# A change to a kernel

A Trainium2 kernel in raw Bass. Each change is traced through the code before it is run; then its result is given, and at the end why.

## The inputs

From the reference program:

~~~python
D_MODEL = 1024
BATCH = 1
SEQ = 512
DEPTH = 1
N_HEADS_NSA = 8
HEAD_DIM = 64
N_KV_GROUPS = 2
HPG = N_HEADS_NSA // N_KV_GROUPS
CMP_BLOCK = 32
CMP_STRIDE = 16
CMP_HIDDEN = 128
SEL_BLOCK = 64
N_SELECT = 16
WINDOW = 512
Q_BLOCK = 128
NSA_W = N_HEADS_NSA * HEAD_DIM
GMLP_WIDTH = 512
GMLP_GROUPS = 4
GMLP_CHUNK = 128
GMLP_GROUP_DIM = GMLP_WIDTH // GMLP_GROUPS
MEM_TOKENS = 256
MEM_HEADS = 4
MEM_HEAD_DIM = 128
MEM_W = MEM_HEADS * MEM_HEAD_DIM
D_FF = -(-8 * D_MODEL // (3 * 256)) * 256
KV_W = 2 * N_KV_GROUPS * HEAD_DIM
GATE_W = 3 * N_HEADS_NSA
IN_W = NSA_W + 3 * KV_W + 2 * GMLP_WIDTH + GATE_W
SPLITS = [NSA_W, NSA_W + KV_W, NSA_W + 2 * KV_W, NSA_W + 3 * KV_W, NSA_W + 3 * KV_W + 2 * GMLP_WIDTH]
EPS = 1e-6
NEG = -1e30
FORCE_SCORE = 1e6
kernel_name = "nsa_gmlp_griffin_gated_hybrid"
_drawn_inputs = setup_inputs
def setup_inputs(seed: int = 0) -> dict:
    key = jax.random.key(seed)
    ks = iter(jax.random.split(key, 40))
    L = DEPTH
    def w(shape, fan_in):
        return jax.random.normal(next(ks), shape, jnp.float32) * fan_in ** -0.5
    def gain(shape):
        return 1.0 + 0.02 * jax.random.normal(next(ks), shape, jnp.float32)
    def small(shape, s):
        return s * jax.random.normal(next(ks), shape, jnp.float32)
    return {
        "x": jax.random.normal(next(ks), (BATCH, SEQ, D_MODEL), jnp.float32),
        "mem": jax.random.normal(next(ks), (BATCH, MEM_TOKENS, D_MODEL), jnp.float32),
        "norm_mix": gain((L, D_MODEL)),
        "w_in": w((L, D_MODEL, IN_W), D_MODEL),
        "w_cmp_k1": w((L, CMP_BLOCK * HEAD_DIM, CMP_HIDDEN), CMP_BLOCK * HEAD_DIM),
        "w_cmp_k2": w((L, CMP_HIDDEN, HEAD_DIM), CMP_HIDDEN),
        "w_cmp_v1": w((L, CMP_BLOCK * HEAD_DIM, CMP_HIDDEN), CMP_BLOCK * HEAD_DIM),
        "w_cmp_v2": w((L, CMP_HIDDEN, HEAD_DIM), CMP_HIDDEN),
        "pe_cmp_k": small((L, CMP_BLOCK, HEAD_DIM), 0.1),
        "pe_cmp_v": small((L, CMP_BLOCK, HEAD_DIM), 0.1),
        "ln_sgu": gain((L, GMLP_WIDTH)),
        "w_spatial": w((L, GMLP_GROUPS, GMLP_CHUNK, GMLP_CHUNK), GMLP_CHUNK),
        "b_spatial": 1.0 + small((L, GMLP_GROUPS, GMLP_CHUNK), 0.1),
        "w_proj_a": w((L, NSA_W, D_MODEL), NSA_W),
        "w_proj_b": w((L, GMLP_WIDTH, D_MODEL), GMLP_WIDTH),
        "w_merge": w((L, D_MODEL, 2 * D_MODEL), D_MODEL),
        "b_merge": small((L, 2 * D_MODEL), 0.1),
        "w_out": w((L, D_MODEL, D_MODEL), D_MODEL),
        "norm_mem_q": gain((L, D_MODEL)),
        "norm_mem_kv": gain((L, D_MODEL)),
        "w_mq": w((L, D_MODEL, MEM_W), D_MODEL),
        "w_mkv": w((L, D_MODEL, 2 * MEM_W), D_MODEL),
        "w_mo": w((L, MEM_W, D_MODEL), MEM_W),
        "norm_ffn": gain((L, D_MODEL)),
        "w_gate_up": w((L, D_MODEL, 2 * D_FF), D_MODEL),
        "w_down": w((L, D_FF, D_MODEL), D_FF),
        "norm_final": gain((D_MODEL,)),
    }
def setup_inputs(seed=0):
    import zlib
    import numpy as np
    out = dict(_drawn_inputs(seed))
    spreads = {}
    factors = {'norm_mix': 4.487,
     'pe_cmp_k': 8.0,
     'pe_cmp_v': 3.872,
     'ln_sgu': 8.0,
     'b_merge': 3.118,
     'norm_mem_q': 8.0,
     'norm_mem_kv': 8.0,
     'norm_ffn': 12.814,
     'norm_final': 7.881}
    for name, (base, spread) in spreads.items():
        noise = np.random.default_rng([zlib.crc32(name.encode()), seed]).standard_normal(out[name].shape)
        drawn = base * np.exp(spread * noise) if base else spread * noise
        out[name] = __import__('jax').numpy.asarray(drawn.astype(out[name].dtype))
    for name, factor in factors.items():
        out[name] = (out[name] * factor).astype(out[name].dtype)
    return out
~~~

## The kernel

This version passes the check below. Parts that the changes do not touch are left out, as marked.

~~~python
from contextlib import ExitStack
import numpy as np
P = 128
T = 512
D = 1024
KT = D // P
TB = T // P
HD = 64
PAIRS = 4
NCMP = 31
CJ = 16
MEM = 256
MB = MEM // P
MH = 4
# ... lines 15 to 66 stand in the diff
def unit_off(qb):
    return P * qb * (qb + 1) // 2
def row_off(kb):
# ... lines 70 to 73 left out
class Steps:
    def __init__(self):
        self.base, self.k, self.turn = 0, 0, None
    def add(self):
# ... lines 78 to 86 left out
def build(nc, wpk, xT, memT, w1d, cst, bsp, out):
# ... lines 88 to 90 left out
    ALU, ACT, AX = mybir.AluOpType, mybir.ActivationFunctionType, mybir.AxisListType.X
    with ExitStack() as ctx:
# ... lines 93 to 95 left out
        def at(name, off, shape, dt=F32):
            n = int(np.prod(shape[1:]))
            assert off + n <= total, (name, off + n)
            return nc.alloc_sbuf_tensor_at(name, shape, dt, offset=base + 4 * off)
        def sem(name):
            return ctx.enter_context(nc.semaphore(name))
# ... lines 102 to 107 left out
        XH = at("x_hi", o, [P, KT, T], F32R)
        OUTT = at("out_t", o, [P, KT, T])
        o += KT * T
        XL = at("x_lo", o, [P, KT, T], F32R)
        o += KT * T
        CST = at("cst", o, [P, NCOL])
        o += NCOL
        ONES = at("ones", o, [P, P]); o += P
        RS = at("rs", o, [P, T]); o += T
        RSM = at("rs_mem", o, [P, MEM]); o += MEM
        ACC = at("acc", o, [P, T]); o += T
        SQ = at("sq", o, [P, 2, T]); o += 2 * T
        Z = at("z", o, [P, 4, T]); o += 4 * T
# ... lines 121 to 134 left out
        H = at("h", z0, [P, KT, T])
        U = at("u", z0, [P, 4, T])
        VT = at("v_tok", z0 + 2048, [P, TB, T])
        MK = at("mk", z0 + 4096, [P, MH, MEM])
        MV = at("mv", z0 + 5120, [P, MB, MH * P])
# ... lines 140 to 157 left out
        HZ = at("hz", z + 17216, [P, 2, 4 * NCMP])
        PP = at("pp", z + 13632, [P, 2, 1280])
        PT = at("pt", z + 16192, [P, 2, 1280])
# ... lines 161 to 170 stand in the diff
        MXL = at("mix_lo", z + 16384, [P, KT, T], F32R)
        HQ = at("hq", z + 20480, [P, 2, T])
        HH = at("hid_hi", z, [P, FT, T], F32R)
        HL = at("hid_lo", z + FT * T, [P, FT, T], F32R)
        def cc(name, a=0, b=None):
            c, w = COL[name]
            return CST[:, c + a:c + (w if b is None else b)]
        IDENT = cc("ident")
        LB = [ctx.enter_context(nc.psum_tensor(f"lin{i}", [P, T], F32)) for i in range(2)]
        SB = [ctx.enter_context(nc.psum_tensor(f"score{i}", [P, T], F32)) for i in range(3)]
        RB = [ctx.enter_context(nc.psum_tensor(f"turn{i}", [P, T], F32)) for i in range(2)]
        OB = ctx.enter_context(nc.psum_tensor("heads", [P, T], F32))
        w_loaded = [sem(f"w_loaded{s}") for s in range(SLOTS)]
        hi_ready = sem("hi_ready")
# ... lines 185 to 194 stand in the diff
        rms_ready = sem("rms_ready")
        panel_half = sem("panel_half")
        panel_free = sem("panel_free")
        s_done, s_free = sem("s_done"), sem("s_free")
        r_done, r_free = sem("r_done"), sem("r_free")
        o_done, o_free = sem("o_done"), sem("o_free")
# ... lines 201 to 211 left out
        mix_ready, mixhi_ready, mixlo_ready = sem("mix_ready"), sem("mixhi_ready"), sem("mixlo_ready")
        act_tanh = sem("act_tanh")
        hid_ready, hidhi_ready, hidlo_ready = sem("hid_ready"), sem("hidhi_ready"), sem("hidlo_ready")
# ... lines 215 to 239 left out
        def _(pool):
            pool.memset(ONES[:, :], 1.0 / D).then_inc(ones_ready, 1)
            pool.memset(PCT[:, :, :], 0.0).then_inc(ones_ready, 1)
            def split(i, s):
                pool.wait_ge(hi_ready, i + 1)
                pool.tensor_tensor(WL[:, s, :, :], WRAW[:, s, :, :], WH[:, s, :, :].bitcast(F32),
                                   ALU.subtract).then_inc(lo_ready, 1)
            with pool.Fori(0, NCHUNK // SLOTS) as g:
                for s in range(SLOTS):
                    split(g * SLOTS + s, s)
            for i in range(NCHUNK // SLOTS * SLOTS, NCHUNK):
# ... lines 251 to 260 stand in the diff
                s = i % SLOTS if s is None else s
                act.wait_ge(w_loaded[s], 16 * (i // SLOTS + 1) if turn is None else turn)
                act.activation(WH[:, s, :, :], WRAW[:, s, :, :], ACT.Copy).then_inc(hi_ready, 1)
# ... lines 264 to 300 stand in the diff
            act.activation(HZ[:, 1, :], HZ[:, 1, :], ACT.Tanh, scale=GC).then_inc(gelu_tanh, 1)
            def turned_values(n, off):
                act.wait_ge(r_done, n + 1)
# ... lines 304 to 307 left out
                ins.then_inc(r_free, 1)
            def keys_hi(off, width):
                act.activation(KH[:, :, off:off + width], KR[:, :, off:off + width], ACT.Copy).then_inc(keyhi_ready, 1)
# ... lines 311 to 327 stand in the diff
                def ahead(k):
                    i = C_ATT + k + 3
                    w_hi(i, i % SLOTS, (i // SLOTS + 1) * 16 + c * 16)
                def exps(u):
                    for qb in range(TB):
                        act.wait_ge(s_free, fil + (2 + 4 * u + qb + 1))
# ... lines 334 to 339 left out
                def turned(u):
                    for f in range(3):
                        k = 2 + 3 * u + f + (2 if u >= 2 else 0)
                        act.wait_ge(r_done, tur + (k + 1))
                        bank = RB[(R_ATT + k) % 2]
# ... lines 345 to 414 left out
            for half in range(2):
                for k in range(4):
                    n = 4 * half + k
                    act.wait_ge(mix_ready, n + 1)
                    act.activation(MXH[:, n, :], Z[:, 2 * (k % 2), :], ACT.Copy, scale=0.5).then_inc(mixhi_ready, 1)
                    w_hi(C_MRG + (4 if half == 0 else 16) + k + 3)
# ... lines 421 to 434 stand in the diff
                                   scale=CST[:, bass.ds(n + COL["gq"][0], 1)]).then_inc(xhi_ready, 1)
# ... lines 436 to 441 stand in the diff
                    if qb % 2 == 0:
                        act.wait_ge(p_max, 2 * n + qb // 2 + 1)
                    j = 4 * (n % 2) + qb
                    bank = SB[(F_CROSS + 2 * n + qb // 2) % 3]
                    ins = act.activation(P2[:, n % 2, qb, :], bank[:, (qb % 2) * MEM:(qb % 2 + 1) * MEM], ACT.Exp,
                                         bias=MN[:, j:j + 1], scale=-1.0, accum_out=DEN[:, j:j + 1])
                    if qb % 2:
# ... lines 449 to 466 stand in the diff
                n = k
                act.wait_ge(h_ready, KT + n + 1)
                act.activation(XH[:, n, :], H[:, n, :], ACT.Copy, scale=cc("gf", n, n + 1)).then_inc(xhi_ready, 1)
                act.wait_ge(acc_ready, 2 * KT + n - 1)
                act.activation(SQ[:, k % 2, :], H[:, n, :], ACT.Square).then_inc(sq_ready, 1)
# ... lines 472 to 474 left out
            with act.Fori(0, FT // 2) as r:
                for k in range(2):
# ... lines 477 to 483 left out
                    act.activation(HH[:, bass.ds(j, 1), :].rearrange("p a n -> p (a n)"), Z[:, 2 * k, :], ACT.Copy,
                                   scale=0.5).then_inc(hidhi_ready, 1)
# ... lines 486 to 494 left out
        def _(dve):
# ... lines 496 to 498 left out
            def x_lo(n, gain, count):
                dve.wait_ge(xhi_ready, count + 1)
                dve.scalar_tensor_tensor(XL[:, n, :], H[:, n, :], gain, XH[:, n, :].bitcast(F32),
                                         ALU.mult, ALU.subtract).then_inc(xlo_ready, 1)
            def add_square(count, first, k2):
                dve.wait_ge(sq_ready, count + 1)
                if first:
                    dve.tensor_copy(ACC[:, :], SQ[:, k2, :]).then_inc(acc_ready, 1)
                else:
                    dve.wait_ge(acc_ready, count)
                    dve.tensor_tensor(ACC[:, :], ACC[:, :], SQ[:, k2, :], ALU.add).then_inc(acc_ready, 1)
            def inverse(n_root, dst):
                dve.wait_ge(rms_ready, n_root)
                dve.reciprocal(dst, dst).then_inc(s_free, 1)
            def times_rms(p, dst, w=T, rs=None, lo=0, hi=P, dlo=None):
# ... lines 514 to 543 stand in the diff
            for s in range(2):
# ... lines 545 to 550 stand in the diff
                        for a in range(2):
                            src = KC[g * HD:(g + 1) * HD, s, :].rearrange(
# ... lines 553 to 557 left out
            def keys_in(p, off):
# ... lines 559 to 563 left out
                ins.then_inc(panel_free, 1)
            def keys_lo(n, off, width):
                dve.wait_ge(keyhi_ready, n)
                dve.tensor_tensor(KL[:, :, off:off + width], KR[:, :, off:off + width],
# ... lines 568 to 575 stand in the diff
            dve.tensor_scalar(HZ[:, 1, :], HZ[:, 1, :], GA, 1.0, ALU.mult, ALU.add).then_inc(dve_step, st.add())
            chain()
            dve.tensor_tensor(HZ[:, 1, :], HZ[:, 1, :], HZ[:, 0, :], ALU.mult).then_inc(gelu_arg, 1)
            dve.wait_ge(gelu_tanh, 1)
            dve.scalar_tensor_tensor(HZ[:, 1, :], HZ[:, 1, :], 1.0, HZ[:, 0, :], ALU.add, ALU.mult).then_inc(gelu_done, 1)
# ... lines 581 to 596 left out
            with dve.Fori(0, PAIRS) as c:
# ... lines 598 to 657 left out
                    dve.tensor_tensor(RC[:, e, :], RC[:, e, :], cc("valid"), ALU.mult).then_inc(dve_step, st.add())
# ... lines 659 to 675 left out
                dve.scalar_tensor_tensor(Z[:, 3, :], Z[:, 3, :], 1.0, Z[:, 2, :], ALU.add, ALU.mult).then_inc(gelu_done, 1)
                dve.wait_ge(chunk_used, C_ATT + 4 + c * 4)
                times_rms(P_ATT + 3, SIG[:, bass.ds(c, 1), :].rearrange("p a n -> p (a n)")).then_inc(panel_free, 1)
                weigh(3)
                dve.wait_ge(onhi_ready, c + 1)
                dve.tensor_tensor(ONL[:, bass.ds(c, 1), :].rearrange("p a n -> p (a n)"), OB[:, :],
# ... lines 682 to 688 stand in the diff
            chain()
            for b in range(TB):
# ... lines 691 to 693 left out
            dve.reciprocal(LS[:, :], LS[:, :]).then_inc(dve_step, st.add())
# ... lines 695 to 737 left out
            def clear_sum():
                dve.memset(ACC[:, :], 0.0).then_inc(dve_step, st.add())
# ... lines 740 to 745 stand in the diff
                    hn = H[:, bass.ds(n, 1), :].rearrange("p a n -> p (a n)")
                    dve.wait_ge(chunk_used, n + (C_OUT + 1))
                    dve.tensor_tensor(hn, hn, LB[(P_OUT + k) % 2][:, :], ALU.add).then_inc(h_ready, 1)
                    dve.wait_ge(h_ready, n + 1)
                    dve.wait_ge(xhi_ready, n + (KT + 1))
                    dve.scalar_tensor_tensor(XL[:, bass.ds(n, 1), :].rearrange("p a n -> p (a n)"), hn,
                                             CST[:, bass.ds(n + COL["gq"][0], 1)],
                                             XH[:, bass.ds(n, 1), :].rearrange("p a n -> p (a n)").bitcast(F32),
                                             ALU.mult, ALU.subtract).then_inc(xlo_ready, 1)
# ... lines 755 to 766 stand in the diff
                    dve.wait_ge(s_done, k + 1)
                    j = 4 * (n % 2) + 2 * f
                    dve.tensor_reduce(MN[:, j:j + 2], SB[k % 3][:, :].rearrange("p (b m) -> p b m", b=2), AX,
                                      ALU.min).then_inc(p_max, 1)
            def cross_weigh(n):
                dve.wait_ge(s_free, F_CROSS + 2 * n + 2)
                j = 4 * (n % 2)
                dve.reciprocal(RD[:, j:j + 4], DEN[:, j:j + 4]).then_inc(dve_step, st.add())
                chain()
                for qb in range(TB):
                    ins = dve.tensor_scalar(P2[:, n % 2, qb, :], P2[:, n % 2, qb, :], RD[:, j + qb:j + qb + 1], None, ALU.mult)
                ins.then_inc(p_ready, 1)
# ... lines 779 to 792 stand in the diff
                if n % 2 == 0:
                    dve.wait_ge(panel_half, KT + n // 2 + 1)
                else:
                    dve.wait_ge(chunk_used, C_MO + n // 2 + 1)
                dve.tensor_tensor(H[:, n, :], H[:, n, :], LB[(P_MO + n) % 2][:, :], ALU.add).then_inc(h_ready, 1)
                dve.wait_ge(xhi_ready, 2 * KT + n + 1)
                dve.scalar_tensor_tensor(XL[:, n, :], H[:, n, :], cc("gf", n, n + 1), XH[:, n, :].bitcast(F32),
                                         ALU.mult, ALU.subtract).then_inc(xlo_ready, 1)
# ... lines 801 to 830 left out
            for n in range(KT):
                dve.scalar_tensor_tensor(OUTT[:, n, :], H[:, n, :], cc("gfin", n, n + 1), RS[:, :],
                                         ALU.mult, ALU.mult).then_inc(out_ready, 1)
        @block.tensor
        def _(pe):
            def bank_free(p):
                q = p - 2
                if q < 0:
# ... lines 839 to 864 stand in the diff
                if s is not None:
                    pe.wait_ge(s, v)
            X = [(k, XH[:, k, :], XL[:, k, :]) for k in range(KT)]
            def s_bank(n, turn=None):
                if n >= 3:
                    pe.wait_ge(s_free, n - 2 if turn is None else turn * F_PAIR + (n - 2))
                return SB[n % 3]
            def r_bank(n, turn=None):
                if n >= 2:
                    pe.wait_ge(r_free, n - 1 if turn is None else turn * R_PAIR + (n - 1))
                return RB[n % 2]
# ... lines 876 to 903 stand in the diff
                for b in range(TB):
                    ins = pe.transpose(bank[:, b * P:(b + 1) * P], Z[:, z, b * P:(b + 1) * P], IDENT)
                ins.then_inc(r_done, 1)
# ... lines 907 to 917 stand in the diff
                        for u in range(CJ):
                            ins = pe.matmul(bank[:, s * 2 * NCMP:(s + 1) * 2 * NCMP], W1[:, s, u, :], G[:, s, u, :],
                                            start=u == 0, stop=u == CJ - 1)
                    ins.then_inc(s_done, 1)
                if j == 4:
                    turn_values(R_SLC, C_IN + 3, 2)
                    pe.wait_ge(gelu_done, 1)
                    bank = s_bank(F_CMP)
# ... lines 926 to 933 left out
            bank = r_bank(R_GATE)
# ... lines 935 to 938 left out
            with pe.Fori(0, PAIRS) as c:
# ... lines 940 to 950 left out
                def scores(u, qb):
                    bank = s_bank(F_ATT + 2 + 4 * u + qb, c)
                    w = (qb + 1) * P
                    query_key(bank[:, 0:w], u // 2, qb, (KS, KW)[u % 2], w).then_inc(s_done, 1)
                def turn(u, f):
                    bank = r_bank(R_ATT + turn_fill(u, f), c)
# ... lines 957 to 977 left out
                for e in range(2):
                    pe.wait_ge(q_ready, c * 2 + (e + 1))
                    bank = s_bank(F_ATT + e, c)
# ... lines 981 to 1020 left out
                for m in range(2):
                    bank = r_bank(R_ATT + 8 + m, c)
# ... lines 1023 to 1042 left out
            for k in range(4):
                x_panel(C_MRG + k, P_MRG + k)
                if k == 1:
                    pe.wait_ge(vn_ready, TB)
                    for g in range(4):
                        bank = s_bank(F_SGU + g)
                        ws, _ = COL["ws"]
# ... lines 1050 to 1056 left out
                two_panels(n)
            for k in range(8):
                x_panel(C_MRG + 8 + k, P_MRG + 12 + k)
# ... lines 1060 to 1071 stand in the diff
                        qb = 2 * f + b
                        ins = pe.matmul(bank[:, b * MEM:(b + 1) * MEM], HQ[:, n % 2, qb * P:(qb + 1) * P], MK[:, n, :],
                                        start=True, stop=True)
                    ins.then_inc(s_done, 1)
# ... lines 1076 to 1122 stand in the diff
                free(P_GU + j)
                panel(C_GU + j, (P_GU + j) % 2, X)
            with pe.Fori(1, FT // 2) as r:
# ... lines 1126 to 1143 stand in the diff
def kernel(**inputs):
    import concourse.bacc as bacc
    from concourse import mybir
# ... lines 1147 to 1155 left out
    mrg, mkv = tiles(f["w_merge"][0]), tiles(f["w_mkv"][0])
    pa, pb = tiles(f["w_proj_a"][0]), tiles(f["w_proj_b"][0])
    wo, mq, mo = tiles(f["w_out"][0]), tiles(f["w_mq"][0]), tiles(f["w_mo"][0])
    gu, dn = tiles(f["w_gate_up"][0]), tiles(f["w_down"][0])
    pack = np.zeros((NCHUNK, P, KT, P), w_in.dtype)
    at = 0
    def put(x, u0=0):
# ... lines 1163 to 1170 stand in the diff
    for c in range(PAIRS):
        put(win[c])
        put(win[10 + c])
        put(win[14 + c])
        put(mrg[c])
    for half in range(2):
# ... lines 1177 to 1179 left out
        for n in range(4 * half, 4 * half + 4):
            put(mrg[KT + n])
        for n in range(4 * half, 4 * half + 4):
            pack[at, :, 0:4] = pa[n]
# ... lines 1184 to 1191 stand in the diff
    for j in range(FT):
        put(gu[j])
        put(gu[FT + j])
# ... lines 1195 to 1198 left out
    cst = np.zeros((P, NCOL), w_in.dtype)
# ... lines 1200 to 1204 left out
    col("gmix", by_tile(f["norm_mix"][0]))
    col("gmem", by_tile(f["norm_mem_kv"][0]))
    col("gq", by_tile(f["norm_mem_q"][0]))
    col("gf", by_tile(f["norm_ffn"][0]))
    col("gfin", by_tile(f["norm_final"]))
    col("bm", by_tile(f["b_merge"][0]))
    col("lng", by_tile(f["ln_sgu"][0]))
# ... lines 1212 to 1245 left out
~~~

## The check

Each version is built for the chip and then run in the instruction-level simulator with its race detector on. The run must end, and the outputs must be finite and agree with the reference within bounds. A version can fail by a data race, a semaphore race, a deadlock, NaN or inf, wrong values, a read of memory that it has not written, or a refusal by the build. The simulator fills memory that was never written with NaN and refuses most reads of bytes that still belong to an earlier tile.

## Change 1, to the kernel above

~~~diff
--- before.py
+++ after.py
@@ -15,52 +15,55 @@
 FT = 2816 // P
 SLOTS = 4
 CW = KT * P
-C_MEM, N_MEM = 0, 8
-C_IN = C_MEM + N_MEM
-N_IN = 7
+C_IN, N_IN = 0, 7
 C_ATT = C_IN + N_IN
 N_ATT = 4 * PAIRS
 C_MRG = C_ATT + N_ATT
 N_MRG = 20
 C_OUT = C_MRG + N_MRG
-C_MQ = C_OUT + KT
-C_MO = C_MQ + MH
+CROSS = ("k0", "k1", "q0", "v0", "q1", "v1", "k2", "q2", "v2", "k3", "q3", "v3")
+C_X = C_OUT + KT
+C_MO = C_X + len(CROSS)
 C_GU = C_MO + KT // 2
 C_DN = C_GU + 2 * FT
 NCHUNK = C_DN + 3 * KT
 P_ATT = C_ATT
 P_MRG = C_MRG
 P_OUT = P_MRG + 28
-P_MQ = P_OUT + KT
-P_MO = P_MQ + MH
+P_X = P_OUT + KT
+P_MO = P_X + len(CROSS)
 P_GU = P_MO + KT
 P_DN = P_GU + 2 * FT
 C_AB = [C_MRG + 4 + n for n in range(4)] + [C_MRG + 16 + n for n in range(4)]
 P_AB = [P_MRG + 4 + 2 * n for n in range(4)] + [P_MRG + 20 + 2 * n for n in range(4)]
-FREE_MQ = P_OUT
-FREE_GU = FREE_MQ + MH
-F_MEMRMS, F_XRMS, F_HID, F_CMP = 0, 1, 2, 3
-F_ATT, F_PAIR = 4, 18
+FREE_X = P_OUT
+FREE_GU = FREE_X + len(CROSS)
+F_XRMS, F_HID, F_CMP = 0, 1, 2
+F_ATT, F_PAIR = 3, 18
 F_SGU = F_ATT + F_PAIR * PAIRS
-F_QRMS = F_SGU + 4
+F_MEMRMS = F_SGU + 4
+F_QRMS = F_MEMRMS + 1
 F_CROSS = F_QRMS + 1
 F_FRMS = F_CROSS + 2 * MH
 F_ORMS = F_FRMS + 1
-R_MEM, R_SLC, R_WIN, R_GATE = 0, 4, 5, 6
-R_ATT, R_PAIR = 7, 16
-R_CROSS = R_ATT + R_PAIR * PAIRS
+R_SLC, R_WIN, R_GATE = 0, 1, 2
+R_ATT, R_PAIR = 3, 16
+R_X = R_ATT + R_PAIR * PAIRS
+R_VT = [R_X + n for n in (0, 5, 6, 9)]
+R_CT = [R_X + n for n in (1, 3, 7, 10)]
 KS, KW, KC_ = 0, T, 2 * T
 KEYW = KC_ + 32
 VS, VW, VC_ = 0, 256, 512
 KVW = VC_ + HD
-_cols = [("gmix", KT), ("gmem", KT), ("gq", KT), ("gf", KT), ("gfin", KT), ("bm", 2 * KT), ("lng", 4),
-         ("slope", 8), ("valid", TB), ("eps", 1), ("eps4", 1), ("w2k", P), ("w2v", HD), ("pe", 64),
+_cols = [("gmix", KT), ("eps", 1), ("eps4", 1), ("gmem", KT), ("gq", KT), ("gf", KT), ("gfin", KT),
+         ("bm", 2 * KT), ("lng", 4), ("slope", 8), ("valid", TB), ("w2k", P), ("w2v", HD), ("pe", 64),
          ("ident", P), ("tri", P), ("tab", 640), ("ws", 4 * P)]
 COL, NCOL = {}, 0
 for _n, _w in _cols:
     COL[_n] = (NCOL, _w)
     NCOL += _w
 NCOL += -NCOL % 8
+FEW = COL["w2k"][0]
 MASKED = 1e32
 SC_MEM = float(P) ** -0.5
 GC, GA = 0.7978845608028654, 0.044715
@@ -161,10 +164,11 @@
         PC = at("pc", z + 18752, [P, 2, TB, 32])
         PCT = at("pct", z + 19008, [P, 2, T])
         DN = at("dn", z + 20032, [P, 2, 640])
-        MRAW = at("mem_raw", z + 8192, [P, KT, MEM])
-        MSQ = at("mem_sq", z + 10240, [P, KT, MEM])
-        MHH = at("mem_hi", z + 13600, [P, KT, MEM], F32R)
-        MHL = at("mem_lo", z + 15648, [P, KT, MEM], F32R)
+        MRAW = at("mem_raw", z + 20480, [P, KT, MEM])
+        MSQ = at("mem_sq", z + 4096, [P, KT, MEM])
+        MSUM = at("mem_sum", z + 6144, [P, MEM])
+        MHH = at("mem_hi", z + 8192, [P, KT, MEM], F32R)
+        MHL = at("mem_lo", z + 10240, [P, KT, MEM], F32R)
         OSH = at("os_hi", z + 8192, [P, 4, T], F32R)
         OSL = at("os_lo", z + 10240, [P, 4, T], F32R)
         MXH = at("mix_hi", z + 12288, [P, KT, T], F32R)
@@ -185,10 +189,12 @@
         lo_ready = sem("lo_ready")
         chunk_used = sem("chunk_used")
         cst_loaded, mem_loaded = sem("cst_loaded"), sem("mem_loaded")
-        x_loaded = [sem("x_loaded0"), sem("x_loaded1")]
+        tables_loaded = sem("tables_loaded")
+        x_loaded = [sem(f"x_loaded{m}") for m in range(KT // 2)]
         w1_loaded, bsp_loaded, h_loaded = sem("w1_loaded"), sem("bsp_loaded"), sem("h_loaded")
         ones_ready = sem("ones_ready")
         memhi_ready, memlo_ready, memsq_ready = sem("memhi_ready"), sem("memlo_ready"), sem("memsq_ready")
+        memsum_ready = sem("memsum_ready")
         xhi_ready, xlo_ready = sem("xhi_ready"), sem("xlo_ready")
         sq_ready, acc_ready = sem("sq_ready"), sem("acc_ready")
         h_ready = sem("h_ready")
@@ -251,10 +257,10 @@
                 split(i, i % SLOTS)
         @block.scalar
         def _(act):
-            act.dma_start(CST[:, :], cst).then_inc(cst_loaded, 16)
-            act.dma_start(MRAW[:, :, :], memT).then_inc(mem_loaded, 16)
-            for m in range(2):
-                act.dma_start(H[:, 4 * m:4 * m + 4, :], xT[:, 4 * m:4 * m + 4, :]).then_inc(x_loaded[m], 16)
+            act.dma_start(CST[:, 0:FEW], cst[:, 0:FEW]).then_inc(cst_loaded, 16)
+            for m in range(KT // 2):
+                act.dma_start(H[:, 2 * m:2 * m + 2, :], xT[:, 2 * m:2 * m + 2, :]).then_inc(x_loaded[m], 16)
+            act.dma_start(CST[:, FEW:NCOL], cst[:, FEW:NCOL]).then_inc(tables_loaded, 16)
             act.dma_start(W1[:, :, :, :], w1d).then_inc(w1_loaded, 16)
             act.dma_start(BB[:, :, :], bsp.partition_broadcast(P)).then_inc(bsp_loaded, 16)
             def w_hi(i, s=None, turn=None):
@@ -264,37 +270,25 @@
             def root(n, width, eps_bank, dst):
                 act.wait_ge(s_done, n + 1)
                 act.activation(dst, eps_bank[:, 0:width], ACT.Sqrt, bias=cc("eps")).then_inc(rms_ready, 1)
-            def x_tile(n, gain, count):
-                act.activation(XH[:, n, :], H[:, n, :], ACT.Copy, scale=gain).then_inc(xhi_ready, 1)
-                if count >= 2:
-                    act.wait_ge(acc_ready, count - 1)
-                act.activation(SQ[:, count % 2, :], H[:, n, :], ACT.Square).then_inc(sq_ready, 1)
+            def square(n):
+                if n >= 2:
+                    act.wait_ge(acc_ready, n - 1)
+                act.activation(SQ[:, n % 2, :], H[:, n, :], ACT.Square).then_inc(sq_ready, 1)
             w_hi(0)
             act.wait_ge(cst_loaded, 16)
-            act.wait_ge(mem_loaded, 16)
-            for k in range(KT):
-                act.activation(MHH[:, k, :], MRAW[:, k, :], ACT.Copy, scale=cc("gmem", k, k + 1)).then_inc(memhi_ready, 1)
-            w_hi(1)
-            act.activation(MSQ[:, :, :], MRAW[:, :, :], ACT.Square).then_inc(memsq_ready, 1)
+            for n in range(KT):
+                act.wait_ge(x_loaded[n // 2], 16)
+                act.activation(XH[:, n, :], H[:, n, :], ACT.Copy, scale=cc("gmix", n, n + 1)).then_inc(xhi_ready, 1)
+                if n == 3:
+                    w_hi(1)
+                if n >= 4:
+                    square(n - 4)
             w_hi(2)
-            root(F_MEMRMS, MEM, SB[F_MEMRMS % 3], RSM[:, :])
-            for i in range(N_MEM):
-                w_hi(i + 3)
-                act.wait_ge(x_loaded[i // 4], 16)
-                x_tile(i, cc("gmix", i, i + 1), i)
-                if i > 4:
-                    n = i - 5
-                    act.wait_ge(r_done, R_MEM + n + 1)
-                    act.activation(MV[:, :, n * P:(n + 1) * P], RB[(R_MEM + n) % 2][:, 0:MEM].rearrange(
-                        "p (b c) -> p b c", b=MB), ACT.Copy).then_inc(r_free, 1)
-            w_hi(11)
-            act.wait_ge(r_done, R_MEM + 4)
-            act.activation(MV[:, :, 3 * P:4 * P], RB[(R_MEM + 3) % 2][:, 0:MEM].rearrange(
-                "p (b c) -> p b c", b=MB), ACT.Copy).then_inc(r_free, 1)
+            for n in range(4, KT):
+                square(n)
             root(F_XRMS, T, SB[F_XRMS % 3], RS[:, :])
-            w_hi(12)
-            w_hi(13)
-            w_hi(14)
+            for i in range(3, 7):
+                w_hi(i)
             act.wait_ge(s_free, F_HID + 1)
             act.activation(HZ[:, 1, :], HZ[:, 0, :], ACT.Square).then_inc(gelu_sq, 1)
             act.wait_ge(gelu_arg, 1)
@@ -311,17 +305,17 @@
             turned_values(R_SLC, VS)
             act.wait_ge(panel_free, C_IN + 3)
             keys_hi(KS, T)
-            w_hi(15)
+            w_hi(7)
             act.wait_ge(panel_free, C_IN + 5)
             keys_hi(KW, T)
             turned_values(R_WIN, VW)
             act.wait_ge(s_free, F_CMP + 1)
             keys_hi(KC_, 32)
-            w_hi(16)
+            w_hi(8)
             act.wait_ge(r_done, R_GATE + 1)
             act.activation(GT[:, :, :], RB[R_GATE % 2][:, 0:TB * 24].rearrange("p (b c) -> p b c", b=TB),
                            ACT.Tanh, scale=0.5).then_inc(r_free, 1)
-            w_hi(17)
+            w_hi(9)
             act.wait_ge(ones_ready, 2)
             with act.Fori(0, PAIRS) as c:
                 pan, fil, tur = P_ATT + c * 4, F_ATT + c * F_PAIR, R_ATT + c * R_PAIR
@@ -421,14 +415,20 @@
                 if half == 0:
                     act.wait_ge(oslo_ready, 4)
                     act.dma_start(H[:, :, :], xT).then_inc(h_loaded, 16)
+                    act.dma_start(MRAW[:, :, :], memT).then_inc(mem_loaded, 16)
                     for k in range(4):
                         gate_tile(k, P_MRG + 12 + k, C_MRG + 8 + k, 4 + k)
                     for k in range(4):
                         gate_tile(4 + k, P_MRG + 16 + k, C_MRG + 12 + k, KT + 4 + k)
+            act.wait_ge(mem_loaded, 16)
+            act.activation(MSQ[:, :, :], MRAW[:, :, :], ACT.Square).then_inc(memsq_ready, 1)
             with act.Fori(0, 2) as r:
                 for k in range(4):
                     n = r * 4 + k
                     act.wait_ge(h_ready, n + 1)
+                    act.activation(MHH[:, bass.ds(n, 1), :].rearrange("p a n -> p (a n)"),
+                                   MRAW[:, bass.ds(n, 1), :].rearrange("p a n -> p (a n)"), ACT.Copy,
+                                   scale=CST[:, bass.ds(n + COL["gmem"][0], 1)]).then_inc(memhi_ready, 1)
                     act.wait_ge(acc_ready, n + (KT - 1))
                     hn = H[:, bass.ds(n, 1), :].rearrange("p a n -> p (a n)")
                     act.activation(XH[:, bass.ds(n, 1), :].rearrange("p a n -> p (a n)"), hn, ACT.Copy,
@@ -436,6 +436,8 @@
                     act.activation(SQ[:, k % 2, :], hn, ACT.Square).then_inc(sq_ready, 1)
                     i = C_OUT + 3 + k
                     w_hi(i, i % SLOTS, r * 16 + (i // SLOTS + 1) * 16)
+            root(F_MEMRMS, MEM, SB[F_MEMRMS % 3], RSM[:, :])
+            w_hi(C_X + 3)
             root(F_QRMS, T, SB[F_QRMS % 3], RS[:, :])
             def cross_exp(n):
                 for qb in range(TB):
@@ -449,18 +451,41 @@
                         ins.then_inc(s_free, 1)
             def cross_turned(n):
                 for b in range(MB):
-                    k = R_CROSS + 2 * n + b
+                    k = R_CT[n] + b
                     act.wait_ge(r_done, k + 1)
                     act.activation(PT2[:, n % 2, b, :], RB[k % 2][:, :], ACT.Copy).then_inc(r_free, 1)
             def cross_o(n):
                 act.wait_ge(o_done, PAIRS + n + 1)
                 act.activation(OXH[:, n, :], OB[:, :], ACT.Copy).then_inc(onhi_ready, 1)
-            for n in range(MH):
-                cross_exp(n)
-                w_hi(C_MQ + n + 3)
-                if n:
-                    cross_turned(n - 1)
-                    cross_o(n - 1)
+            def memory_values(n):
+                act.wait_ge(r_done, R_VT[n] + 1)
+                act.activation(MV[:, :, n * P:(n + 1) * P], RB[R_VT[n] % 2][:, 0:MEM].rearrange(
+                    "p (b c) -> p b c", b=MB), ACT.Copy).then_inc(r_free, 1)
+            w_hi(C_X + 4)
+            w_hi(C_X + 5)
+            cross_exp(0)
+            w_hi(C_X + 6)
+            memory_values(0)
+            w_hi(C_X + 7)
+            cross_exp(1)
+            cross_turned(0)
+            w_hi(C_X + 8)
+            w_hi(C_X + 9)
+            cross_o(0)
+            cross_turned(1)
+            w_hi(C_X + 10)
+            memory_values(1)
+            cross_exp(2)
+            cross_o(1)
+            w_hi(C_X + 11)
+            w_hi(C_MO)
+            memory_values(2)
+            cross_turned(2)
+            w_hi(C_MO + 1)
+            cross_exp(3)
+            cross_o(2)
+            memory_values(3)
+            w_hi(C_MO + 2)
             cross_turned(3)
             cross_o(3)
             for k in range(KT):
@@ -514,30 +539,14 @@
                 rs = RS if rs is None else rs
                 return dve.tensor_tensor(dst, LB[p % 2][lo:hi, 0:w], rs[lo:hi, 0:w], ALU.mult)
             dve.wait_ge(cst_loaded, 16)
-            for g in range(4):
-                w = CST[:, COL["ws"][0] + g * P:COL["ws"][0] + (g + 1) * P]
-                dve.tensor_tensor(w, w, cc("tri"), ALU.mult)
+            for n in range(KT):
+                x_lo(n, cc("gmix", n, n + 1), n)
+                if n >= 4:
+                    add_square(n - 4, n == 4, n % 2)
+            for n in range(4, KT):
+                add_square(n, False, n % 2)
             dve.tensor_scalar(BH[:, :], cc("bm"), 0.5, None, ALU.mult).then_inc(o_free, 1)
-            dve.wait_ge(mem_loaded, 16)
-            for k in range(KT):
-                dve.wait_ge(memhi_ready, k + 1)
-                dve.scalar_tensor_tensor(MHL[:, k, :], MRAW[:, k, :], cc("gmem", k, k + 1), MHH[:, k, :].bitcast(F32),
-                                         ALU.mult, ALU.subtract).then_inc(memlo_ready, 1)
-            inverse(1, RSM[:, :])
-            for i in range(N_MEM):
-                dve.wait_ge(x_loaded[i // 4], 16)
-                x_lo(i, cc("gmix", i, i + 1), i)
-                add_square(i, i == 0, i % 2)
-                dve.wait_ge(s_free, 1)
-                dve.wait_ge(chunk_used, i + 1)
-                if i < MH:
-                    times_rms(i, MK[:, i, :], MEM, RSM).then_inc(panel_free, 1)
-                else:
-                    if i >= MH + 2:
-                        dve.wait_ge(r_done, R_MEM + i - MH - 1)
-                    times_rms(i, Z[:, i % 2, 0:MEM], MEM, RSM).then_inc(panel_free, 1)
-            inverse(2, RS[:, :])
-            dve.wait_ge(memlo_ready, KT)
+            inverse(1, RS[:, :])
             dve.memset(KR[:, :, KC_:KEYW], 0.0).then_inc(dve_step, st.add())
             dve.memset(KV[:, :, VC_:KVW], 0.0).then_inc(dve_step, st.add())
             dve.wait_ge(s_free, F_XRMS + 1)
@@ -545,6 +554,8 @@
                 dve.wait_ge(chunk_used, C_IN + s + 1)
                 times_rms(C_IN + s, KC[:, s, :]).then_inc(panel_free, 1)
                 dve.wait_ge(panel_free, C_IN + s + 1)
+                if s == 0:
+                    dve.wait_ge(tables_loaded, 16)
                 pe, _ = COL["pe"]
                 for g in range(2):
                     for par in range(2):
@@ -568,8 +579,10 @@
                                   KH[:, :, off:off + width].bitcast(F32), ALU.subtract).then_inc(keylo_ready, 1)
             keys_in(C_IN + 2, KS)
             dve.wait_ge(chunk_used, C_IN + 4)
-            dve.wait_ge(r_done, R_MEM + 4)
             times_rms(C_IN + 3, Z[:, 2, :]).then_inc(panel_free, 1)
+            for g in range(4):
+                w = CST[:, COL["ws"][0] + g * P:COL["ws"][0] + (g + 1) * P]
+                dve.tensor_tensor(w, w, cc("tri"), ALU.mult)
             dve.wait_ge(s_done, F_HID + 1)
             dve.tensor_copy(HZ[:, 0, :], SB[F_HID % 3][:, 0:4 * NCMP]).then_inc(s_free, 1)
             dve.wait_ge(gelu_sq, 1)
@@ -682,7 +695,7 @@
                                   ONH[:, bass.ds(c, 1), :].rearrange("p a n -> p (a n)").bitcast(F32),
                                   ALU.subtract).then_inc(o_free, 1)
             st.leave(PAIRS)
-            dve.wait_ge(r_free, R_CROSS)
+            dve.wait_ge(r_free, R_X)
             for b in range(TB):
                 ins = dve.bn_stats(BN[:, b, :], VT[:, b, :])
             ins.then_inc(dve_step, st.add())
@@ -740,6 +753,8 @@
                 chain()
             clear_sum()
             dve.wait_ge(h_loaded, 16)
+            dve.wait_ge(memsq_ready, 1)
+            dve.tensor_reduce(MSUM[:, :], MSQ[:, :, :].rearrange("p k t -> p t k"), AX, ALU.add).then_inc(memsum_ready, 1)
             with dve.Fori(0, 2) as r:
                 for k in range(4):
                     n = r * 4 + k
@@ -755,12 +770,29 @@
                     dve.wait_ge(sq_ready, n + (KT + 1))
                     dve.wait_ge(acc_ready, n + KT)
                     dve.tensor_tensor(ACC[:, :], ACC[:, :], SQ[:, k % 2, :], ALU.add).then_inc(acc_ready, 1)
-            inverse(3, RS[:, :])
-            dve.wait_ge(s_free, F_QRMS + 1)
+                    dve.wait_ge(memhi_ready, n + 1)
+                    dve.scalar_tensor_tensor(MHL[:, bass.ds(n, 1), :].rearrange("p a n -> p (a n)"),
+                                             MRAW[:, bass.ds(n, 1), :].rearrange("p a n -> p (a n)"),
+                                             CST[:, bass.ds(n + COL["gmem"][0], 1)],
+                                             MHH[:, bass.ds(n, 1), :].rearrange("p a n -> p (a n)").bitcast(F32),
+                                             ALU.mult, ALU.subtract).then_inc(memlo_ready, 1)
+            inverse(2, RSM[:, :])
+            dve.wait_ge(s_free, F_MEMRMS + 1)
             def cross_q(n):
-                dve.wait_ge(chunk_used, C_MQ + n + 1)
-                dve.scalar_tensor_tensor(HQ[:, n % 2, :], LB[(P_MQ + n) % 2][:, :], -SC_MEM, RS[:, :],
+                j = CROSS.index(f"q{n}")
+                dve.wait_ge(chunk_used, C_X + j + 1)
+                dve.scalar_tensor_tensor(HQ[:, n % 2, :], LB[(P_X + j) % 2][:, :], -SC_MEM, RS[:, :],
                                          ALU.mult, ALU.mult).then_inc(panel_free, 1)
+            def memory_key(n):
+                j = CROSS.index(f"k{n}")
+                dve.wait_ge(chunk_used, C_X + j + 1)
+                times_rms(P_X + j, MK[:, n, :], MEM, RSM).then_inc(panel_free, 1)
+            def memory_value(n):
+                j = CROSS.index(f"v{n}")
+                dve.wait_ge(chunk_used, C_X + j + 1)
+                if n >= 2:
+                    dve.wait_ge(r_done, R_VT[n - 2] + 1)
+                times_rms(P_X + j, Z[:, n % 2, 0:MEM], MEM, RSM).then_inc(panel_free, 1)
             def cross_max(n):
                 for f in range(2):
                     k = F_CROSS + 2 * n + f
@@ -779,14 +811,31 @@
             def cross_o_lo(n):
                 dve.wait_ge(onhi_ready, PAIRS + n + 1)
                 dve.tensor_tensor(OXL[:, n, :], OB[:, :], OXH[:, n, :].bitcast(F32), ALU.subtract).then_inc(o_free, 1)
+            memory_key(0)
+            memory_key(1)
+            inverse(3, RS[:, :])
+            dve.wait_ge(s_free, F_QRMS + 1)
             cross_q(0)
-            for n in range(MH):
-                cross_max(n)
-                if n < 3:
-                    cross_q(n + 1)
-                cross_weigh(n)
-                if n:
-                    cross_o_lo(n - 1)
+            memory_value(0)
+            cross_max(0)
+            cross_weigh(0)
+            cross_q(1)
+            cross_max(1)
+            memory_value(1)
+            cross_weigh(1)
+            memory_key(2)
+            cross_o_lo(0)
+            cross_q(2)
+            cross_max(2)
+            cross_o_lo(1)
+            memory_value(2)
+            cross_weigh(2)
+            memory_key(3)
+            cross_q(3)
+            cross_max(3)
+            cross_o_lo(2)
+            memory_value(3)
+            cross_weigh(3)
             cross_o_lo(3)
             clear_sum()
             for n in range(KT):
@@ -839,26 +888,30 @@
                     return None, 0
                 if q < P_OUT:
                     return panel_free, q + 1
-                if q < P_MQ:
+                if q < P_X:
                     return h_ready, q - P_OUT + 1
                 if q < P_MO:
-                    return panel_free, FREE_MQ + q - P_MQ + 1
+                    return panel_free, FREE_X + q - P_X + 1
                 if q < P_GU:
                     return h_ready, KT + q - P_MO + 1
                 if q < P_DN:
                     return panel_free, FREE_GU + q - P_GU + 1
                 return h_ready, 2 * KT + q - P_DN + 1
-            def panel(i, bank, units, w=T, shift=None, first=True, last=True, done=None):
+            def panel(i, bank, units, w=T, shift=None, first=True, last=True, done=None, ready=None):
                 s = i % SLOTS
-                if first or len(units) == KT or units[0][0] == 0:
-                    pe.wait_ge(lo_ready, i + 1 if shift is None else shift + (i + 1))
+                if shift is None:
+                    pe.wait_ge(lo_ready, i + 1)
+                else:
+                    pe.wait_ge(lo_ready, shift + (i + 1))
                 for m, (u, hi, lo) in enumerate(units):
+                    if ready is not None:
+                        pe.wait_ge(ready[0], ready[1] + m)
                     end = last and m == len(units) - 1
                     dst = LB[bank][:, 0:w]
                     pe.matmul(dst, WH[:, s, u, :], hi, start=first and m == 0, stop=False)
                     pe.matmul(dst, WH[:, s, u, :], lo, start=False, stop=False)
                     ins = pe.matmul(dst, WL[:, s, u, :], hi, start=False, stop=end)
-                if last or len(units) == KT:
+                if last or units[-1][0] == KT - 1:
                     ins.then_inc(chunk_used if done is None else done, 1)
             def free(p):
                 s, v = bank_free(p)
@@ -876,28 +929,7 @@
             def mean_square(n, count):
                 pe.wait_ge(acc_ready, count)
                 pe.matmul(s_bank(n)[:, :], ONES[:, :], ACC[:, :], start=True, stop=True).then_inc(s_done, 1)
-            M = [(k, MHH[:, k, :], MHL[:, k, :]) for k in range(KT)]
             pe.wait_ge(ones_ready, 1)
-            def memory_turn(n):
-                pe.wait_ge(panel_free, MH + n + 1)
-                bank = r_bank(R_MEM + n)
-                for b in range(MB):
-                    ins = pe.transpose(bank[:, b * P:(b + 1) * P], Z[:, n % 2, b * P:(b + 1) * P], IDENT)
-                ins.then_inc(r_done, 1)
-            for i in range(N_MEM):
-                if i == 0:
-                    pe.wait_ge(memlo_ready, KT)
-                free(i)
-                panel(C_MEM + i, i % 2, M, MEM)
-                if i == 0:
-                    pe.wait_ge(memsq_ready, 1)
-                    for k in range(KT):
-                        ins = pe.matmul(SB[F_MEMRMS][:, 0:MEM], ONES[:, :], MSQ[:, k, :], start=k == 0, stop=k == KT - 1)
-                    ins.then_inc(s_done, 1)
-                if i > MH:
-                    memory_turn(i - MH - 1)
-            mean_square(F_XRMS, KT)
-            pe.wait_ge(xlo_ready, KT)
             def turn_values(n, p, z):
                 pe.wait_ge(panel_free, p + 1)
                 bank = r_bank(n)
@@ -907,11 +939,17 @@
             for j in range(N_IN):
                 i = C_IN + j
                 free(i)
-                panel(i, i % 2, X)
                 if j == 0:
-                    memory_turn(3)
+                    panel(i, i % 2, X, ready=(xlo_ready, 1))
+                elif j == 1:
+                    panel(i, i % 2, X[0:4], last=False)
+                    mean_square(F_XRMS, KT)
+                    panel(i, i % 2, X[4:KT], first=False)
+                else:
+                    panel(i, i % 2, X)
                 if j == 3:
                     pe.wait_ge(w1_loaded, 16)
+                    pe.wait_ge(tables_loaded, 16)
                     pe.wait_ge(g_ready, 2)
                     bank = s_bank(F_HID)
                     for s in range(2):
@@ -1060,12 +1098,14 @@
             for n in range(4, 8):
                 two_panels(n)
             MX = [(k, MXH[:, k, :], MXL[:, k, :]) for k in range(KT)]
-            pe.wait_ge(mixlo_ready, KT)
             for j in range(KT):
                 free(P_OUT + j)
-                panel(C_OUT + j, (P_OUT + j) % 2, MX)
+                panel(C_OUT + j, (P_OUT + j) % 2, MX, ready=(mixlo_ready, 1) if j == 0 else None)
+                if j == KT - 2:
+                    pe.wait_ge(memsum_ready, 1)
+                    pe.matmul(s_bank(F_MEMRMS)[:, 0:MEM], ONES[:, :], MSUM[:, :], start=True, stop=True).then_inc(s_done, 1)
             def cross_scores(n):
-                pe.wait_ge(panel_free, FREE_MQ + n + 1)
+                pe.wait_ge(panel_free, FREE_X + CROSS.index(f"q{n}") + 1)
                 for f in range(2):
                     bank = s_bank(F_CROSS + 2 * n + f)
                     for b in range(2):
@@ -1076,47 +1116,65 @@
             def cross_turn(n):
                 pe.wait_ge(p_ready, 16 + n + 1)
                 for b in range(MB):
-                    bank = r_bank(R_CROSS + 2 * n + b)
+                    bank = r_bank(R_CT[n] + b)
                     for qb in range(TB):
                         ins = pe.transpose(bank[:, qb * P:(qb + 1) * P], P2[:, n % 2, qb, b * P:(b + 1) * P], IDENT)
                     ins.then_inc(r_done, 1)
             def cross_values(n):
                 pe.wait_ge(o_free, PAIRS + n + 1)
                 for b in range(MB):
-                    pe.wait_ge(r_free, R_CROSS + 2 * n + b + 1)
+                    pe.wait_ge(r_free, R_CT[n] + b + 1)
                     ins = pe.matmul(OB[:, :], MV[:, b, n * P:(n + 1) * P], PT2[:, n % 2, b, :], start=b == 0, stop=b == MB - 1)
                 ins.then_inc(o_done, 1)
-            def mq_panel(n):
-                free(P_MQ + n)
-                panel(C_MQ + n, (P_MQ + n) % 2, X)
-            pe.wait_ge(xlo_ready, 2 * KT)
-            mq_panel(0)
+            M = [(k, MHH[:, k, :], MHL[:, k, :]) for k in range(KT)]
+            def cross_panel(name, ready=None):
+                j = CROSS.index(name)
+                free(P_X + j)
+                panel(C_X + j, (P_X + j) % 2, X if name[0] == "q" else M, T if name[0] == "q" else MEM, ready=ready)
+            def memory_turn(n):
+                pe.wait_ge(panel_free, FREE_X + CROSS.index(f"v{n}") + 1)
+                bank = r_bank(R_VT[n])
+                for b in range(MB):
+                    ins = pe.transpose(bank[:, b * P:(b + 1) * P], Z[:, n % 2, b * P:(b + 1) * P], IDENT)
+                ins.then_inc(r_done, 1)
+            cross_panel("k0", ready=(memlo_ready, 1))
+            cross_panel("k1")
             mean_square(F_QRMS, 2 * KT)
-            mq_panel(1)
+            cross_panel("q0", ready=(xlo_ready, KT + 1))
+            cross_panel("v0")
             cross_scores(0)
-            mq_panel(2)
+            cross_panel("q1")
+            memory_turn(0)
+            cross_scores(1)
             cross_turn(0)
-            cross_scores(1)
+            cross_panel("v1")
+            cross_panel("k2")
             cross_values(0)
-            mq_panel(3)
             cross_turn(1)
+            cross_panel("q2")
+            memory_turn(1)
             cross_scores(2)
             cross_values(1)
+            cross_panel("v2")
+            cross_panel("k3")
+            cross_panel("q3")
+            memory_turn(2)
             cross_turn(2)
             cross_scores(3)
             cross_values(2)
+            cross_panel("v3")
+            memory_turn(3)
             cross_turn(3)
             cross_values(3)
-            pe.wait_ge(o_free, PAIRS + MH + 1)
             for m in range(KT // 2):
                 for b in range(2):
                     free(P_MO + 2 * m + b)
                     panel(C_MO + m, (P_MO + b) % 2, [(4 * b + k, OXH[:, k, :], OXL[:, k, :]) for k in range(4)],
-                          done=panel_half if b == 0 else None)
-            pe.wait_ge(xlo_ready, 3 * KT)
+                          done=panel_half if b == 0 else None,
+                          ready=(o_free, PAIRS + 2) if m == b == 0 else None)
             for j in range(2):
                 free(P_GU + j)
-                panel(C_GU + j, (P_GU + j) % 2, X)
+                panel(C_GU + j, (P_GU + j) % 2, X, ready=(xlo_ready, 2 * KT + 1) if j == 0 else None)
                 if j == 0:
                     mean_square(F_FRMS, 3 * KT)
             for j in range(2, 4):
@@ -1126,18 +1184,12 @@
                 for j in range(4):
                     pe.wait_ge(panel_free, r * 4 + (FREE_GU + j - 1))
                     panel(C_GU + j, (P_GU + j) % 2, X, shift=r * 4)
-            pe.wait_ge(hidlo_ready, FT)
             HID = [(k % KT, HH[:, k, :], HL[:, k, :]) for k in range(FT)]
-            def down(n, shift=None):
+            for n in range(KT):
+                free(P_DN + n)
                 for m in range(3):
-                    panel(C_DN + 3 * n + m, (P_DN + n) % 2, HID[KT * m:KT * (m + 1)], shift=shift,
-                          first=m == 0, last=m == 2)
-            for n in range(2):
-                free(P_DN + n)
-                down(n)
-            for n in range(2, KT):
-                free(P_DN + n)
-                down(n)
+                    panel(C_DN + 3 * n + m, (P_DN + n) % 2, HID[KT * m:KT * (m + 1)], first=m == 0, last=m == 2,
+                          ready=(hidlo_ready, KT * m + 1) if n == 0 else None)
             mean_square(F_ORMS, 4 * KT)
 def arena_base(nc, arena, total):
     return nc.sbuf_base - 4 * total
@@ -1163,8 +1215,6 @@
         nonlocal at
         pack[at, :, u0:u0 + x.shape[1]] = x
         at += 1
-    for n in range(8):
-        put(mkv[n])
     for n in range(4, 10):
         put(win[n])
     put(tiles(gates)[0])
@@ -1184,8 +1234,9 @@
             put(pb[n], 4)
     for n in range(8):
         put(wo[n])
-    for n in range(MH):
-        put(mq[n])
+    for name in CROSS:
+        n = int(name[1])
+        put({"k": mkv[n], "v": mkv[MH + n], "q": mq[n]}[name[0]])
     for m in range(4):
         pack[at, :, 0:4] = mo[2 * m]
         put(mo[2 * m + 1], 4)
~~~

### Trace

1. Hunks in order.
- Constants: the memory chunks leave the front; CROSS (12 panels) replaces the four mq panels; F_*, R_* and the CST columns are renumbered; FEW is added.
- Arena: MRAW, MSQ, MHH, MHL move; MSUM is new.
- Semaphores: tables_loaded, four x_loaded, memsum_ready.
- ACT: split CST load, new start order, late memT load, MSQ ahead of the out loop, MHH in the out loop, reordered cross section with memory_values.
- DVE: new start, MSUM, MHL in the out loop, RSM, memory_key/memory_value, reordered cross section.
- PE: panel gains `ready`; IN starts first; MEMRMS sits inside OUT; cross panels, memory_turn; MO, GU and DN waits by unit.
- Host: pack order.

2. Chunk counts. After: C_ATT=7, C_MRG=23, C_OUT=43, C_X=51, C_MO=63, C_GU=67, NCHUNK=67+44+24=135. Before: 15, 31, 51, C_GU=67, 135. C_ATT and C_OUT keep their value mod 4 (3), so the looped slots hold. The host writes 7 IN chunks first and then CROSS in name order, matching C_X+j.

3. Panel counts. P_OUT=51, P_X=59, P_MO=71, P_GU=79; FREE_X=51, FREE_GU=63. DVE bumps panel_free in the order k0 k1 q0 v0 q1 v1 k2 q2 v2 k3 q3 v3, the same as the PE's cross_panel order. Panel 59 waits h_ready 57-51+1=7 and panel 60 waits 8. These agree.

4. `panel`: does the split j==1 count twice? `X[0:4], last=False` ends at unit 3, not 7, so there is no increment; `X[4:KT], first=False` increments once. The DN pieces m=0,1 end at `k % KT`=7 and increment; m=2 has `last`. Each chunk counts once.

5. Start. DVE x_lo waits xhi_ready n+1, and ACT raised that after x_loaded[n//2], so H is covered. ACT square n waits acc_ready n-1 before reusing SQ[n%2]. Columns gmix, eps, bm lie before w2k, hence inside FEW; DVE waits `tables_loaded` at s==0 before pe, ws and tri, and PE waits it at j==3, before IDENT at j==4. XRMS, HID, CMP take s_done 1, 2, 3, and rms_ready goes XRMS 1, MEMRMS 2, QRMS 3, as `inverse` asks.

6. Score banks. F_SGU=75, F_MEMRMS=79, F_QRMS=80, F_CROSS=81. PE issues SGU, then MEMRMS at OUT j=6, then QRMS after k1, then the scores: the same order. `inverse(2, RSM)` raises s_free to 80 and `inverse(3, RS)` to 81.

7. Memory buffers. MRAW z+20480..22528 shares bytes with HQ z+20480..21504. DVE writes HQ in cross_q(0), after its own MHL reads of MRAW, each of which waited memhi_ready n+1; so ACT's reads are over, and `dve.wait_ge(s_free, F_QRMS + 1)` orders the DVE side. MHH/MHL cover OSH/OSL; ACT writes MHH n after h_ready n+1, so the OUT panel, and the two_panels ahead of it on PE, are done. MSQ at z+4096 sits among tiles whose offsets are left out; no claim is made there.

8. Turn banks. R_X=67. R_VT=67,72,73,76; R_CT=68,70,74,77, two fills each. PE order: memory_turn(0) 67, cross_turn(0) 68-69, cross_turn(1) 70-71, memory_turn(1) 72, memory_turn(2) 73, cross_turn(2) 74-75, memory_turn(3) 76, cross_turn(3) 77-78. ACT frees in that order. Numbers and parities agree.

9. Deadlock in the cross section? ACT's w_hi(C_X+j) needs chunk C_X+j-4 used. w_hi(C_X+5) precedes cross_exp(0) and needs k1; PE runs k1 before QRMS. w_hi(C_X+9) precedes cross_o(0) and needs v1, which PE runs before cross_values(0); k2 there needs hi of C_X+6, already made. memory_values(1) needs memory_turn(1) after q2 = C_X+7, made before. memory_values(2) needs q3 = C_X+10, made before. w_hi(C_MO) needs v2, which follows cross_values(1). DVE memory_value(2) waits r_done 68, long past. No cycle appears.

10. Who orders MV before cross_values? The stationary operand is `MV[:, b, n * P:(n + 1) * P]`, written by ACT in memory_values(n), whose increment takes r_free to R_VT[n]+1. cross_values(n) waits only `r_free, R_CT[n] + b + 1` and o_free.
- n=0: write at r_free 68; waits 69, 70. Covered.
- n=1: write at r_free 73; waits 71, 72. Not covered.
- n=2: write at 74; waits 75, 76. Covered.
- n=3: write at 77; waits 78, 79. Covered.

11. Does another wait close n=1? ACT order: cross_o(0), cross_turned(1) (r_free 72), w_hi(C_X+10), memory_values(1) (r_free 73), cross_exp(2). PE order: cross_turn(1), q2, memory_turn(1), cross_scores(2), cross_values(1).
- o_free 6 comes from cross_o_lo(0), which follows cross_o(0): before memory_values(1) on ACT.
- cross_scores(2) fills 85 and 86 and waits s_free 83 and 84; 84 is the first half of cross_exp(1), earlier on ACT.
- Its panel_free wait is DVE's cross_q(2), which waits chunk_used and stands behind cross_o_lo(0); again nothing later on ACT.
- memory_turn(1)'s r_bank(72) waits r_free 71. q2's lo_ready needs only hi of C_X+7.
- The first PE wait that reaches past 73 is memory_turn(3) or later, after the read.
So ACT's write of MV columns 128..255 and PE's read of them have no order. memory_values(1) even stands behind w_hi(C_X+10), which needs a freshly loaded slot. The Trainium skill's architecture page says engines run in parallel and synchronise only through semaphores, so nothing implicit helps.

12. Other reuse. P2[0] is rewritten by cross_exp(2) after cross_turned(0) saw r_done. PT2[0] is rewritten by cross_turned(2) after cross_o(0). Z[:,1] in memory_value(3) waits r_done 73, its turn. MK n precedes q n on DVE. MO's o_free waits 6..9 match the OXL writes. These hold.

13. Forecast: one fault, certain in the order of waits, in cross_values(1): the r_free threshold 72 admits PE before ACT's MV write at 73. The race detector should report it. If PE really arrives first, stale or unwritten MV bytes would be read, which ranks second, as the same fault seen by another check.

Verdict before the run: it fails with a data race (chance of passing: 4 in 100).

### Result

The version failed with a data race.

~~~text
RaceCondition: Single-core race (core 0)
READ(mv_79) without proper synchronization with prior op WRITE(mv_79) which is Activation instruction #362, but this READ is only synchronized with Activation instructions through #359.
Prior Instruction I-849 : ACT Activation wait:S[r_done]>=73 out=[dt.float32@mv_79_set+128:[[1024, 128], [512, 2], [1, 128]]] in=[dt.float32@turn0_set:[[512, 128], [1, 256]], 0, 1, 0] func=ActivationFunctionType.Copy  update:S[r_free]++1
Current Instruction I-3824 :  PE Matmult wait:S[r_free]>=71 out=[dt.float32@heads_set:[[512, 128], [1, 512]]] in=[dt.float32@pt2_87_set+1024:[[2048, 128], [1, 512]], dt.float32@mv_79_set+128:[[1024, 128], [1, 128]]] start_tensor_calc=True stop_tensor_calc=False tile_size=(128, 128) tile_position=(0, 0) 
~~~

## Trying a fix

Step 10, with step 11, found this. The reader is the first matmul of `cross_values(1)`, waiting `r_free` 71. The writer is `memory_values(1)`, which waits `r_done` 73 and raises `r_free` to 73. Each matmul needs the later of its PT2 and MV increments.

~~~diff
--- before.py
+++ after.py
@@ -1124,5 +1124,5 @@
                 pe.wait_ge(o_free, PAIRS + n + 1)
                 for b in range(MB):
-                    pe.wait_ge(r_free, R_CT[n] + b + 1)
+                    pe.wait_ge(r_free, max(R_CT[n] + b, R_VT[n]) + 1)
                     ins = pe.matmul(OB[:, :], MV[:, b, n * P:(n + 1) * P], PT2[:, n % 2, b, :], start=b == 0, stop=b == MB - 1)
                 ins.then_inc(o_done, 1)
~~~

Both waits of n=1 become 73, which covers PT2 at 71 and 72 and the MV write. The other heads keep their counts. No cycle forms: PE issues `memory_turn(1)` before `cross_values(1)`, and `w_hi(C_X + 10)` needs only k2's chunk, used earlier. No space or count changes. The remaining risk is a second fault hidden behind this one, chiefly reuse of bytes by `MSQ`, `MHH` or `P2` where offsets are left out. Chance of passing: 80 in 100.

The patched version passed the check.

The pass confirms the missing order; the patched version was not run on a chip. The patch cures the fault: 73 is the count that the `MV` write itself raises, so no allowed overlap is lost, and the change stands whole. No other printed place needs the same mend. The forecast's "needs only k2's chunk, used earlier" is too narrow: `w_hi` itself waits `w_loaded`, the slot's freshly loaded weights. The code that issues those loads is left out, so that part of the argument against a cycle rests on the pass.

## Why change 1 failed

The rule: unless another chain of waits orders the write before the read, the count that the reader's wait asks for must be at least the count raised by the last write that the read depends on. It follows from the Trainium skill's architecture overview: engines synchronise only through semaphores, and unsynchronised access to the same memory is a real hazard.

In the passing kernel all of `MV` was written at r_free 1 to 4, while the first wait of `cross_values` was `R_CROSS` + 1 = 72, so the threshold covered it.

On a chip, PE could multiply stale or unwritten `MV` bytes; not run.

The trace in hindsight. The verdict was right, by the true cause; step 10 decided it.

One part of step 11 is false: "The first PE wait that reaches past 73 is memory_turn(3) or later". In `cross_turn(2)`, fill 74 waits r_free 73, which already covers the write, and fill 75 waits 74. Both follow the read, so the finding stands.

Step 7 left `MSQ` open because the offsets there are left out; the patched version passes the simulator check with that placement. Steps 9 and 12 found no cycle or further reuse fault, and that pass agrees.

To carry over. When a change moves a buffer's producer from long before its readers into an interleaved sequence on another engine, compare, for each index, the semaphore value its write raises with the value each read waits for; one index may fall short while the others are covered. Where one falls short, look for another wait that orders the pair before calling it a race.
